# Order of the attention-phase steps: preparation and first query step of head pair 2

A Trainium2 kernel in Tile, reviewed for correctness before it was run.

## The reference

~~~python
import jax, jax.numpy as jnp
from jax import lax
import numpy as np
D_MODEL = 1024
BATCH = 1
SEQ = 512
DEPTH = 1
DEC_BATCH = 1
DEC_SEQ = 64
PAST_LEN = 256
CHUNK = 64
Q_BLOCK = 128
EPS = 1e-6
SSD_HEADS = 8
SSD_HEAD_DIM = 64
SSD_WIDTH = SSD_HEADS * SSD_HEAD_DIM
SSD_GROUPS = 2
D_STATE = 128
CONV_W = 4
CONV_DIM = SSD_WIDTH + 2 * SSD_GROUPS * D_STATE
MLA_HEADS = 8
QK_NOPE = 64
QK_ROPE = 32
V_HEAD = 64
Q_LORA = 256
KV_LORA = 128
MLA_WIDTH = MLA_HEADS * V_HEAD
ROPE_BASE = 10000.0
MIX_WIDTH = SSD_WIDTH + MLA_WIDTH
S_Z = SSD_WIDTH
S_XBC = S_Z + CONV_DIM
S_DT = S_XBC + SSD_HEADS
S_Q = S_DT + Q_LORA
IN_PROJ = S_Q + KV_LORA + QK_ROPE
D_FF = -(-(8 * D_MODEL) // (3 * 256)) * 256
kernel_name = "hybrid_ssd_mla_streaming_step"
def rmsnorm(x, w):
    xf = x.astype(jnp.float32)
    y = xf * lax.rsqrt(jnp.mean(xf * xf, axis=-1, keepdims=True) + EPS)
    return (y * w.astype(jnp.float32)).astype(x.dtype)
def rope_tables(pos):
    inv = 1.0 / (ROPE_BASE ** (jnp.arange(0, QK_ROPE, 2, dtype=jnp.float32) / QK_ROPE))
    ang = pos.astype(jnp.float32)[:, None] * inv[None, :]
    return jnp.cos(ang), jnp.sin(ang)
def apply_rope(x, cos, sin):
    x1, x2 = jnp.split(x.astype(jnp.float32), 2, axis=-1)
    return jnp.concatenate([x1 * cos - x2 * sin, x1 * sin + x2 * cos], axis=-1).astype(x.dtype)
def causal_conv(u, buf, w, b):
    T = u.shape[1]
    up = jnp.concatenate([buf.astype(u.dtype), u], axis=1)
    y = b
    for k in range(CONV_W):
        y = y + up[:, k:k + T] * w[k]
    return jax.nn.silu(y), up[:, -(CONV_W - 1):]
def ssd_scan(xh, dt, A, Bm, Cm, h0):
    b, T = xh.shape[:2]
    L = min(CHUNK, T)
    nc = T // L
    hg = SSD_HEADS // SSD_GROUPS
    f32 = jnp.float32
    def to_chunks(a):
        return jnp.moveaxis(a.reshape((b, nc, L) + a.shape[2:]), 1, 0)
    xc = to_chunks(xh.astype(f32).reshape(b, T, SSD_GROUPS, hg, SSD_HEAD_DIM))
    dtc = to_chunks(dt.reshape(b, T, SSD_GROUPS, hg))
    Bc = to_chunks(Bm.astype(f32))
    Cc = to_chunks(Cm.astype(f32))
    causal = jnp.tril(jnp.ones((L, L), dtype=bool))[None, :, :, None, None]
    A_g = A.reshape(SSD_GROUPS, hg)
    def step(h, inp):
        x, d, Bk, Ck = inp
        cum = jnp.cumsum(d * A_g, axis=1)
        seg = cum[:, :, None] - cum[:, None, :]
        decay = jnp.where(causal, jnp.exp(jnp.where(causal, seg, 0.0)), 0.0)
        cb = jnp.einsum('blgn,bsgn->blsg', Ck, Bk)
        wts = decay * cb[..., None] * d[:, None]
        y = jnp.einsum('blsgh,bsghp->blghp', wts, x)
        y = y + jnp.einsum('blgn,bghpn,blgh->blghp', Ck, h, jnp.exp(cum))
        last = cum[:, -1]
        w_end = jnp.exp(last[:, None] - cum) * d
        h_new = jnp.exp(last)[..., None, None] * h + jnp.einsum('blgh,blghp,blgn->bghpn', w_end, x, Bk)
        return h_new, y
    h_init = h0.astype(f32).reshape(b, SSD_GROUPS, hg, SSD_HEAD_DIM, D_STATE)
    hT, ys = lax.scan(step, h_init, (xc, dtc, Bc, Cc))
    y = jnp.moveaxis(ys, 0, 1).reshape(b, T, SSD_HEADS, SSD_HEAD_DIM)
    return y, hT.reshape(b, SSD_HEADS, SSD_HEAD_DIM, D_STATE).astype(h0.dtype)
def mla_attend(q_lat, q_rope, q_pos, keys_c, keys_r, k_pos):
    b, T = q_lat.shape[:2]
    qb = min(Q_BLOCK, T)
    nb = T // qb
    scale = (QK_NOPE + QK_ROPE) ** -0.5
    k_chunk = k_pos // CHUNK
    def block(args):
        ql, qr, qp = args
        s = (jnp.einsum('bqhl,bkl->bhqk', ql, keys_c, preferred_element_type=jnp.float32)
             + jnp.einsum('bqhr,bkr->bhqk', qr, keys_r, preferred_element_type=jnp.float32))
        mask = k_chunk[None, :] <= (qp // CHUNK)[:, None]
        s = jnp.where(mask, s * scale, -jnp.inf)
        pr = jax.nn.softmax(s, axis=-1).astype(keys_c.dtype)
        return jnp.einsum('bhqk,bkl->bqhl', pr, keys_c)
    def split(a):
        return jnp.moveaxis(a.reshape((b, nb, qb) + a.shape[2:]), 1, 0)
    out = lax.map(block, (split(q_lat), split(q_rope), q_pos.reshape(nb, qb)))
    return jnp.moveaxis(out, 0, 1).reshape(b, T, MLA_HEADS, KV_LORA)
def hybrid_layer(x, ckv_past, krope_past, ssm_h0, conv_buf, p):
    b, T, _ = x.shape
    P = ckv_past.shape[1]
    h = rmsnorm(x, p['norm_mix'])
    proj = h @ p['w_in']
    z = proj[..., :S_Z]
    xbc = proj[..., S_Z:S_XBC]
    dt_raw = proj[..., S_XBC:S_DT]
    cq = proj[..., S_DT:S_Q]
    ckv_raw = proj[..., S_Q:]
    xbc, conv_new = causal_conv(xbc, conv_buf, p['conv_w'], p['conv_b'])
    xs = xbc[..., :SSD_WIDTH]
    Bm = xbc[..., SSD_WIDTH:SSD_WIDTH + SSD_GROUPS * D_STATE].reshape(b, T, SSD_GROUPS, D_STATE)
    Cm = xbc[..., SSD_WIDTH + SSD_GROUPS * D_STATE:].reshape(b, T, SSD_GROUPS, D_STATE)
    dt = jax.nn.softplus(dt_raw.astype(jnp.float32) + p['dt_bias'].astype(jnp.float32))
    A = -jnp.exp(p['a_log'].astype(jnp.float32))
    xh = xs.reshape(b, T, SSD_HEADS, SSD_HEAD_DIM)
    y, h_new = ssd_scan(xh, dt, A, Bm, Cm, ssm_h0)
    y = y + p['d_skip'].astype(jnp.float32)[:, None] * xh.astype(jnp.float32)
    y = y.reshape(b, T, SSD_WIDTH) * jax.nn.silu(z.astype(jnp.float32))
    y_ssd = rmsnorm(y, p['ssd_norm']).astype(x.dtype)
    q_pos = P + jnp.arange(T)
    cos, sin = rope_tables(q_pos)
    q = (rmsnorm(cq, p['q_norm']) @ p['w_uq']).reshape(b, T, MLA_HEADS, QK_NOPE + QK_ROPE)
    q_nope = q[..., :QK_NOPE]
    q_rope = apply_rope(q[..., QK_NOPE:], cos[:, None], sin[:, None])
    c_kv = rmsnorm(ckv_raw[..., :KV_LORA], p['kv_norm'])
    k_rope = apply_rope(ckv_raw[..., KV_LORA:], cos, sin)
    q_lat = jnp.einsum('bthd,lhd->bthl', q_nope, p['w_uk'])
    keys_c = jnp.concatenate([ckv_past.astype(c_kv.dtype), c_kv], axis=1)
    keys_r = jnp.concatenate([krope_past.astype(k_rope.dtype), k_rope], axis=1)
    o_lat = mla_attend(q_lat, q_rope, q_pos, keys_c, keys_r, jnp.arange(P + T))
    o = jnp.einsum('bthl,lhd->bthd', o_lat, p['w_uv']).reshape(b, T, MLA_WIDTH)
    x = x + jnp.concatenate([y_ssd, o], axis=-1) @ p['w_out']
    hf = rmsnorm(x, p['norm_ffn'])
    x = x + (jax.nn.silu(hf @ p['w_gate']) * (hf @ p['w_up'])) @ p['w_down']
    return x, c_kv, k_rope, h_new, conv_new
def setup_inputs(seed: int = 0) -> dict:
    key = jax.random.key(seed)
    ks = jax.random.split(key, 32)
    f32 = jnp.float32
    nrm = lambda k, shape, s: jax.random.normal(k, shape, f32) * s
    gain = lambda k, shape: 1.0 + 0.02 * jax.random.normal(k, shape, f32)
    dt0 = jnp.exp(jax.random.uniform(ks[20], (DEPTH, SSD_HEADS), f32, np.log(1e-3), np.log(1e-1)))
    return {
        "x_prompt": jax.random.normal(ks[0], (BATCH, SEQ, D_MODEL), f32),
        "x_sample": jax.random.normal(ks[1], (DEC_BATCH, DEC_SEQ, D_MODEL), f32),
        "cache_mla_ckv": jax.random.normal(ks[2], (DEPTH, DEC_BATCH, PAST_LEN, KV_LORA), f32),
        "cache_mla_krope": jax.random.normal(ks[3], (DEPTH, DEC_BATCH, PAST_LEN, QK_ROPE), f32),
        "state_ssm": nrm(ks[4], (DEPTH, DEC_BATCH, SSD_HEADS, SSD_HEAD_DIM, D_STATE), 0.1),
        "state_conv": jax.random.normal(ks[5], (DEPTH, DEC_BATCH, CONV_W - 1, CONV_DIM), f32),
        "w_in": nrm(ks[6], (DEPTH, D_MODEL, IN_PROJ), D_MODEL ** -0.5),
        "w_uq": nrm(ks[7], (DEPTH, Q_LORA, MLA_HEADS * (QK_NOPE + QK_ROPE)), Q_LORA ** -0.5),
        "w_uk": nrm(ks[8], (DEPTH, KV_LORA, MLA_HEADS, QK_NOPE), KV_LORA ** -0.5),
        "w_uv": nrm(ks[9], (DEPTH, KV_LORA, MLA_HEADS, V_HEAD), KV_LORA ** -0.5),
        "w_out": nrm(ks[10], (DEPTH, MIX_WIDTH, D_MODEL), MIX_WIDTH ** -0.5),
        "norm_mix": gain(ks[11], (DEPTH, D_MODEL)),
        "q_norm": gain(ks[12], (DEPTH, Q_LORA)),
        "kv_norm": gain(ks[13], (DEPTH, KV_LORA)),
        "ssd_norm": gain(ks[14], (DEPTH, SSD_WIDTH)),
        "conv_w": nrm(ks[15], (DEPTH, CONV_W, CONV_DIM), CONV_W ** -0.5),
        "conv_b": nrm(ks[16], (DEPTH, CONV_DIM), 0.01),
        "dt_bias": dt0 + jnp.log(-jnp.expm1(-dt0)),
        "a_log": jnp.log(jax.random.uniform(ks[17], (DEPTH, SSD_HEADS), f32, 1.0, 16.0)),
        "d_skip": 1.0 + 0.1 * jax.random.normal(ks[18], (DEPTH, SSD_HEADS), f32),
        "norm_ffn": gain(ks[19], (DEPTH, D_MODEL)),
        "w_gate": nrm(ks[21], (DEPTH, D_MODEL, D_FF), D_MODEL ** -0.5),
        "w_up": nrm(ks[22], (DEPTH, D_MODEL, D_FF), D_MODEL ** -0.5),
        "w_down": nrm(ks[23], (DEPTH, D_FF, D_MODEL), D_FF ** -0.5),
        "norm_final": gain(ks[24], (D_MODEL,)),
    }
def reference(x_prompt, x_sample, cache_mla_ckv, cache_mla_krope, state_ssm, state_conv,
              w_in, w_uq, w_uk, w_uv, w_out, norm_mix, q_norm, kv_norm, ssd_norm,
              conv_w, conv_b, dt_bias, a_log, d_skip, norm_ffn, w_gate, w_up, w_down, norm_final):
    xp, xs = x_prompt, x_sample
    bp = xp.shape[0]
    p_ckv, p_kr, p_ssm, p_conv = [], [], [], []
    s_ckv, s_kr, s_ssm, s_conv = [], [], [], []
    for l in range(DEPTH):
        p = {"w_in": w_in[l], "w_uq": w_uq[l], "w_uk": w_uk[l], "w_uv": w_uv[l], "w_out": w_out[l],
             "norm_mix": norm_mix[l], "q_norm": q_norm[l], "kv_norm": kv_norm[l], "ssd_norm": ssd_norm[l],
             "conv_w": conv_w[l], "conv_b": conv_b[l], "dt_bias": dt_bias[l], "a_log": a_log[l],
             "d_skip": d_skip[l], "norm_ffn": norm_ffn[l], "w_gate": w_gate[l], "w_up": w_up[l],
             "w_down": w_down[l]}
        xp, ckv, kr, hs, cb = hybrid_layer(
            xp,
            jnp.zeros((bp, 0, KV_LORA), xp.dtype),
            jnp.zeros((bp, 0, QK_ROPE), xp.dtype),
            jnp.zeros((bp, SSD_HEADS, SSD_HEAD_DIM, D_STATE), state_ssm.dtype),
            jnp.zeros((bp, CONV_W - 1, CONV_DIM), xp.dtype),
            p)
        p_ckv.append(ckv); p_kr.append(kr); p_ssm.append(hs); p_conv.append(cb)
        xs, ckv, kr, hs, cb = hybrid_layer(xs, cache_mla_ckv[l], cache_mla_krope[l], state_ssm[l], state_conv[l], p)
        s_ckv.append(ckv); s_kr.append(kr); s_ssm.append(hs); s_conv.append(cb)
    y_prompt = rmsnorm(xp, norm_final)
    y_sample = rmsnorm(xs, norm_final)
    return (y_prompt, y_sample,
            jnp.stack(p_ckv), jnp.stack(p_kr), jnp.stack(p_ssm), jnp.stack(p_conv),
            jnp.stack(s_ckv), jnp.stack(s_kr), jnp.stack(s_ssm), jnp.stack(s_conv))
_drawn_inputs = setup_inputs
def setup_inputs(seed=0):
    import zlib
    import numpy as np
    out = dict(_drawn_inputs(seed))
    spreads = {}
    factors = {'q_norm': 8.0,
     'kv_norm': 2.739,
     'ssd_norm': 4.772,
     'conv_b': 3.564,
     'norm_ffn': 4.526,
     'norm_final': 8.09,
     'cache_mla_krope': 3.032}
    for name, (base, spread) in spreads.items():
        noise = np.random.default_rng([zlib.crc32(name.encode()), seed]).standard_normal(out[name].shape)
        drawn = base * np.exp(spread * noise) if base else spread * noise
        out[name] = __import__('jax').numpy.asarray(drawn.astype(out[name].dtype))
    for name, factor in factors.items():
        out[name] = (out[name] * factor).astype(out[name].dtype)
    return out
~~~

## The kernel before

This version passed the check below.

Parts that the change does not touch are left out, as marked.

~~~python
from contextlib import ExitStack
import numpy as np
import concourse.bacc as bacc
import concourse.bass as bass
import concourse.tile as tile
from concourse import mybir
from concourse.bass_utils import run_bass_kernel_spmd
from concourse._compat import with_exitstack
F32 = mybir.dt.float32
F32R = mybir.dt.float32r
AF = mybir.ActivationFunctionType
ALU = mybir.AluOpType
AX = mybir.AxisListType.X
PSUM = bass.MemoryType.PSUM
DRAM = bass.MemoryType.DRAM
P = 128
D = 1024
KT = D // P
TP, TS = 512, 64
T = TP + TS
TH = T // 2
PAST = 256
NKEY = T + PAST
H = 8
LQ, LKV = 256, 128
NOPE, ROPE, HD = 64, 32, 64
DFF = 2816
FT = DFF // P
FH = FT // 2
EPS = 1e-6
SCALE = (NOPE + ROPE) ** -0.5
UPW = 3 + TP + 3 + TS
LAST = 18
C_NM, C_NF, C_NL, C_QN, C_KN, C_SN = 0, 8, 16, 24, 26, 27
C_CW, C_CB, C_DS, C_DB, C_AL, C_N = 31, 63, 71, 75, 83, 91
WT_XBC, WT_Z = 0, 8
SM_M = 48
ORDER_CONV = "c3 c6 D c0 c2 U K R c4 c1 c5 c7 Q"
ORDER_SSD = "z0 a4 e4 b4 a0 z2 z1 s4 e0 a1 e1 z3 b0 P g4 s0 a2 g0 b1 s1 v0 v1 e2 a3 e3 g1 p0 b2 q00 k00 k01 q01 p1 k11 s2 b3 s3 g3 g2 k10 q10"
ORDER_ATT = "q11 N S03 y0 y1 y2 S01 S02 S00 S04 S13 y3 T00 X t0 S12 S11 T02 T01 F0 S14 p2 q20 V0 k20 k21 q21 S23 S10 W0 p3 T11 S24 S22 q30 F2 T12 T10 S21 k30 q31 k31 F3 S20 t1 V1 W1 S33 S32 T20 S30 t2 T21 T22 S34 V2 W2 T32 S31 F4 F5 F7 T31 T30 t3 F6 W3 V3"
ORDER_FFN = "O0 O1 Q0 G0 O2 x0 O3 Q1 Q3 O5 x1 Q2 O4 Q4 O6 x2 O7 Q5 x3 Q7 Q6"
@with_exitstack
def hybrid_layer_kernel(ctx: ExitStack, tc: tile.TileContext, a, o):
    nc = tc.nc
    pe, act, dve, pool, sp = nc.tensor, nc.scalar, nc.vector, nc.gpsimd, nc.sync
    def open_pool(name, **kw):
        p = tc.tile_pool(name=name, reuse_waits="tile", **kw)
        return p, p.__enter__()
    def close(p):
        p.__exit__(None, None, None)
    cst = ctx.enter_context(tc.tile_pool(name="cst", bufs=1))
    tpool = ctx.enter_context(tc.tile_pool(name="tpool", bufs=7))
    wpool = ctx.enter_context(tc.tile_pool(name="wpool", bufs=7))
    midp = ctx.enter_context(tc.tile_pool(name="midp", bufs=1))
    cpool = ctx.enter_context(tc.tile_pool(name="cpool", bufs=5))
    a_, apool = open_pool("apool", bufs=4)
    y_, ypool = open_pool("ypool", bufs=4, side="right")
    dpool = ctx.enter_context(tc.tile_pool(name="dpool", bufs=1, space=DRAM))
    psA_, psA = open_pool("psA", bufs=2, space=PSUM)
    def slot(pl, tag, name, **kw):
        return pl.tile([P, 2, T], F32, tag=tag, name=name, **kw)
    def tmp(name, w=T):
        return tpool.tile([P, UPW], F32, tag="t", name=name)[:, :w]
    def halves(ap):
        return ap.rearrange("p (a b) -> p a b", a=2)
    par = cst.tile([P, C_N], F32, name="par")
    act.dma_start(par, a["par"])
    act.preload_act_table_set("natural_log_exp_and_others")
    ident = cst.tile([P, P], F32, name="ident")
    upper = cst.tile([P, P], F32, name="upper")
    ones = cst.tile([P, P], F32, name="ones")
    pool.memset(ones, 1.0)
    epsb = cst.tile([P, 1], F32, name="epsb")
    pool.memset(epsb, EPS)
    nepsb = cst.tile([P, 1], F32, name="nepsb")
    pool.memset(nepsb, -0.5 * EPS)
    def col(c):
        return par[:, c : c + 1]
    wout = [wpool]
    def wslot(wp, name, dt=F32):
        return wp.tile([P, 1024], dt, tag="w", name=name)
    def split_weights(raw, name, wp=None):
        n = raw.shape[1]
        hi, lo = (wslot(wp or wout[0], f"{z}_{name}", F32R)[:, :n] for z in ("wh", "wl"))
        act.copy(hi, raw)
        dve.tensor_tensor(lo, raw, hi.bitcast(F32), ALU.subtract)
        return hi, lo
    def weights(src, n, name):
        raw = wslot(wpool, f"wr_{name}")
        sp.dma_start(raw[:, :n], src)
        return split_weights(raw[:, :n], name)
    def product(ps, terms, n, start=True, stop=True, m=P):
        last = len(terms) - 1
        for k, ((whi, wlo), (xhi, xlo)) in enumerate(terms):
            for i, (w, x) in enumerate(((whi, xhi), (whi, xlo), (wlo, xhi))):
                for hf in range(2):
                    pe.matmul(
                        ps[:m, hf, :n], w, x[:, hf * n : (hf + 1) * n],
                        start=start and k == 0 and i == 0, stop=stop and k == last and i == 2,
                    )
    def wk(w, k, m=P):
        return tuple(z[:, k * m : (k + 1) * m] for z in w)
    def hilo(s):
        r = s.bitcast(F32R)
        return r[:, 0], r[:, 1]
    def split_scaled(s, src, g):
        act.activation(s.bitcast(F32R)[:, 0], src, AF.Copy if g is None else AF.Identity, scale=1.0 if g is None else g)
        if g is None:
            dve.tensor_tensor(s.bitcast(F32R)[:, 1], src, s[:, 0], ALU.subtract)
        else:
            dve.scalar_tensor_tensor(s.bitcast(F32R)[:, 1], src, g, s[:, 0], ALU.mult, ALU.subtract)
    def sum_squares(ssq, src, first):
        if first:
            act.activation(ssq, src, AF.Square)
        else:
            q = tmp("sq", src.shape[1])
            act.activation(q, src, AF.Square)
            dve.tensor_tensor(ssq, ssq, q, ALU.add)
    def mm_tile(name):
        return psA.tile([P, 2, 512], F32, tag="mm", name=name)
    def channel_sums(ssq, ps):
        for hf in range(2):
            pe.matmul(ps[:, hf, :TH], ones, ssq[:, hf * TH : (hf + 1) * TH], start=True, stop=True)
        return ps
    def norm_steps(R, src, n, view=lambda z: z, eps=True):
        w = R.shape[1] if len(R.shape) == 2 else T
        y0, nv, u = (view(tmp(f"nr_{z}", w)) for z in "yvu")
        def first():
            act.activation(y0, src, AF.Ln, scale=1.0 / n, bias=epsb if eps else 0.0)
            dve.tensor_scalar(nv, src, -0.5 / n, -0.5 * EPS if eps else 0.0, ALU.mult, ALU.add)
            act.activation(y0, y0, AF.Exp, scale=-0.5)
            act.activation(u, y0, AF.Square)
        def second():
            dve.tensor_tensor(u, u, nv, ALU.mult)
            dve.scalar_tensor_tensor(R, u, 1.5, y0, ALU.add, ALU.mult)
        return first, second, nv
    def norm_half(R, src, n, view=lambda z: z):
        first, second, nv = norm_steps(R, src, n, view)
        first()
        second()
        return nv
    def norm_factor(R, ps, n):
        norm_half(halves(R), ps[:, :, :TH], n, halves)
    NF = 3
    psS_, psS = open_pool("psS", bufs=1, space=PSUM)
    st_, st = open_pool("st", bufs=3, side="right")
    xs = []
    ssq = tmp("ssq_x")
    R1 = cst.tile([P, T], F32, name="R1")
    R1h = halves(R1)
    pss = [psS.tile([P, 2, 512], F32, name=f"ps_first{i}") for i in range(2)] + [mm_tile("ps_first2")]
    warm = mm_tile("ps_warm")
    for i in range(8):
        pe.matmul(warm[:, 0, :P], ones, ones, start=True, stop=True)
    xsd, bc, sz = (midp.tile([P, 4, T], F32, tag=z, name=z) for z in ("xsd", "bc", "sz"))
    xrs = []
    for k in range(KT):
        xr = (xsd, bc)[k // 4][:, k % 4]
        xrs.append(xr)
        sp.dma_start(xr, a["xT"][:, k])
        wr = st.tile([P, NF * P], F32, tag="raw", name=f"wr_first{k}", bufs=KT)
        wh = st.tile([P, NF * P], F32R, tag="hi", name=f"wh_first{k}")
        wl = st.tile([P, NF * P], F32R, tag="lo", name=f"wl_first{k}")
        sp.dma_start(wr, a["w_first"][:, k])
        s = slot(ypool if k < 4 else apool, "a1" if k < 4 else "a2", f"xs{k}")
        xs.append(hilo(s))
        split_scaled(s, xr, col(C_NM + k))
        (dve.tensor_copy if k == 0 else act.copy)(wh, wr)
        dve.tensor_tensor(wl, wr, wh.bitcast(F32), ALU.subtract)
        sum_squares(ssq, xr, k == 0)
        if k == KT - 1:
            with tc.high_priority(60):
                norm_factor(R1, channel_sums(ssq, mm_tile("ps_norm")), D)
        for i in range(NF):
            product(pss[i], [(wk((wh, wl), i), xs[k])], TH, start=k == 0, stop=k == KT - 1)
    close(st_)
    ck_, ckp = open_pool("ckp", bufs=1, side="right")
    ckv = ckp.tile([P, 2, NKEY], F32R, name="ckv")
    krall = ckp.tile([ROPE, NKEY], F32, name="krall")
    qk_, qkp = open_pool("qkp", bufs=1, side="right")
    qk_bufs = [
        (qkp.tile([100, 2, T], F32, name=f"qs{i}"), qkp.tile([100, 2, NKEY], F32, name=f"ks{i}")) for i in range(2)
    ]
    for z, n, v, k0 in ((0, T, -1e30, 0), (1, NKEY, 1.0, 64)):
        m = qk_bufs[0][z][96:100]
        pool.memset(m, v)
        for sign in (1, -1):
            pool.affine_select(
                out=m, in_=m, pattern=[[0, 2], [sign, n]], compare_op=ALU.is_ge, fill=0.0,
                base=-k0 if sign > 0 else k0 + 63, channel_multiplier=-128 * sign,
            )
        pool.dma_start(qk_bufs[1][z][96:100], m)
    rot_, rotp = open_pool("rotp", bufs=1, side="right")
    ckf = slot(cpool, "c", "ckf").rearrange("p a b -> p (a b)")[:, :NKEY]
    ssy = R1
    sp.dma_start(ident, a["ident"])
    sp.dma_start(ckf[:, T:], a["cache_ckvT"])
    ckr = tmp("ckr")
    dve.tensor_tensor(halves(ckr), pss[0][:, :, :TH], R1h, ALU.mult)
    cq = slot(cpool, "c", "cq")
    cs = slot(cpool, "c", "cos_sin")
    sp.dma_start(cs, a["cos_sin"])
    ssq2, ssk = tmp("ssq2"), tmp("ssk")
    Rq = tmp("Rq")
    for k in range(2):
        dve.tensor_tensor(halves(cq[:, k]), pss[1 + k][:, :, :TH], R1h, ALU.mult)
    close(psS_)
    psB_, psb = open_pool("psB", bufs=2, space=PSUM)
    def small_ps(tag, name):
        return psb.tile([P, 512], F32, tag=tag, name=name)
    def norm_ps():
        return psb.tile([P, 2, 512], F32, tag="nm", name="ps_norm", bufs=1)
    def steps(order, **do):
        for z in order.split():
            do[z[0]](*(int(i) for i in z[1:]))
    def in_tile(t, m=P):
        w = weights(a["w_in"][t][:, : KT * m], KT * m, f"in{t}")
        ps = mm_tile(f"ps_in{t}")
        product(ps, [(wk(w, k, m), xs[k]) for k in range(KT)], TH, m=m)
        return ps[:m, :, :TH]
    k1, k2, kr1, kr2, kt, qt0, qt1 = (
        rotp.tile([P, T], F32, name=z) for z in ("k1", "k2", "kr1", "kr2", "kt", "qt0", "qt1")
    )
    wsm = rotp.tile([P, KT, SM_M], F32, name="w_small")
    sp.dma_start(wsm, a["w_small"])
    dve.tensor_tensor(wsm, wsm, par[:, C_NM : C_NM + KT].unsqueeze(2).to_broadcast([P, KT, SM_M]), ALU.mult)
    pss_ = mm_tile("ps_small")[:, 0, :TH]
    for k in range(KT):
        for hf in range(2):
            pe.matmul(
                pss_[64 * hf : 64 * hf + SM_M], wsm[:, k], xrs[k][:, hf * TH : (hf + 1) * TH],
                start=k == 0, stop=k == KT - 1,
            )
    for hf in range(2):
        cols = slice(hf * TH, (hf + 1) * TH)
        for z, r0, n in ((k1, 0, 24), (k2, 32, 16)):
            r = slice(64 * hf + r0, 64 * hf + r0 + n)
            dve.tensor_tensor(z[0:n, cols], pss_[r], R1[r, cols], ALU.mult)
    sum_squares(ssk, ckr, True)
    for k in range(2):
# ... lines 241 to 256 left out
    NCH = 5
    NC8 = NCH * H
    g1 = lambda name, w=NC8: ckp.tile([P, w], F32, name=name)
# ... lines 260 to 262 left out
    cumT = ckp.tile([NC8, P], F32, name="cumT")
    cumD = dpool.tile([NC8, P], F32, name="cumD")
# ... lines 265 to 299 left out
    hcw = cst.tile([P, 40], F32, name="hcw")
    dve.tensor_scalar(hcw, par[:, C_CW : C_CW + 40], 0.5, None, ALU.mult)
    hist = cst.tile([P, 8, 3], F32, name="hist")
    sp.dma_start(hist, a["state_convT"])
    nconv = cst.tile([P, 8, 6], F32, name="nconv")
# ... lines 305 to 355 left out
    def bank(tag, name):
        return (psq if tag == "sc" else psh).tile([P, 512], F32, tag=tag, name=name, bufs={"sc": 3, "pp": 3, "hm": 2}[tag])
# ... lines 358 to 376 left out
    hs = sd.tile([P, 512], F32, tag="hT", name="h_s0", bufs=3)
# ... lines 378 to 380 left out
    def chunk_a(c):
        L = P if c < 4 else TS
        t0 = c * P
        tk = slice(t0, t0 + L)
        cb = sd.tile([P, H, P], F32, tag="cumb", name=f"cumb{c}")
        sp.dma_start(cb, cumD[c * H : c * H + H].unsqueeze(0).to_broadcast([P, H, P]))
        el = sd.tile([P, H], F32, tag="el", name=f"el{c}")
        act.activation(el, cb[:, :, L - 1], AF.Exp)
        ecp = sd.tile([P, 4, P], F32, tag="ecp", name=f"ecp{c}")
# ... lines 390 to 395 left out
        xdt = sd.tile([P, 512], F32, tag="xdt", name=f"xdt{c}")
# ... lines 397 to 404 left out
        bt = sd.tile([P, 256], F32, tag="bt", name=f"bt{c}")
        act.copy(bt[:L], pb[:L, :256])
        half[c] = L, tk, cb, ecp, el, xdt, pb, bt
    def chunk_e(c):
# ... lines 409 to 413 left out
        E = sd.tile([P, H, P], F32, tag="E", name=f"E{c}")
# ... lines 415 to 417 left out
        xw = sd.tile([P, 512], F32, tag="xw", name=f"xw{c}")
# ... lines 419 to 449 left out
    def chunk_s(c):
# ... lines 451 to 455 left out
        hn = sd.tile([P, 512], F32, tag="hT", name=f"h_{c}", bufs=3)
# ... lines 457 to 468 left out
    def gate(c):
        L = P if c < 4 else TS
# ... lines 471 to 479 left out
    KTILES = [(i * P, P) for i in range(4)] + [(TP, TS), (T, P), (T + P, P)]
# ... lines 481 to 523 left out
    def soft(p, i, scs, nk):
        n = len(scs)
        mx = ap_.tile([P, 2], F32, tag="mx", name="mx", bufs=4)
        sm = ap_.tile([P, 2], F32, tag="sm", name="sm", bufs=4)
        pr = ap_.tile([P, n, nk], F32, tag=f"pr{i}", name=f"pr_{p}_{i}", bufs=2)
# ... lines 529 to 554 left out
    SBLOCKS = ((0, 0, TS), (1, TS, P), (2, TS + P, P))
    def turn(p, b0):
        bs = ((0,), (1,), (2, 3))[b0]
        w = sum(4 - b for b in bs) * P
        pt = ap_.tile([P, 2, w], F32, tag=f"pt{bs[0]}", name=f"pt{p}_{bs[0]}")
# ... lines 560 to 567 left out
    def turn_s(p):
        pt = ap_.tile([P, 3 * P], F32, tag="pts", name=f"pts{p}")
# ... lines 570 to 625 left out
    def load_x2():
        for i2, tag in enumerate(("bc", "sz")):
            z = midp.tile([P, 4, T], F32, tag=tag, name=f"x2_{i2}")
# ... lines 629 to 632 left out
    steps(
        ORDER_ATT, g=gate, N=norm_y, y=cat_tile, X=load_x2, S=scores, T=turn, t=turn_s, V=values, W=values_s,
        F=lambda t: out_tile((0,), t), **pairs,
    )
# ... lines 637 to 640 left out
    w2pool = ctx.enter_context(tc.tile_pool(name="w2pool", bufs=11, reuse_waits="tile"))
    xop = ctx.enter_context(tc.tile_pool(name="xop", bufs=1, reuse_waits="tile"))
    fz = midp.tile([P, 4, T], F32, tag="xsd", name="fz")
# ... lines 644 to 647 left out
    def x_operands(kp):
        last = len(xops) == 3
        if last:
            close(y_)
            pl = ctx.enter_context(tc.tile_pool(name="xop_last", bufs=1, reuse_waits="tile"))
        z = (pl if last else xop).tile([P, 2, 7, TH], F32, name=f"xop{kp}")
# ... lines 654 to 698 left out
    KPS = tuple(int(z[1]) for z in ORDER_FFN.split() if z[0] == "x")
    PRODUCTS = (("A11", XB11), ("A12", XB21), ("S4", XB22), ("A22", XT4), ("S1", XT1), ("S2", XT2), ("S3", XT3))
# ... lines 701 to 712 left out
    HC = [slice(hf * TH, (hf + 1) * TH) for hf in range(2)]
# ... lines 714 to 720 left out
    ORDER = (1, 6, 2, 5, 3, 7, 4)
# ... lines 722 to 758 left out
    def pair_operands(k):
        b = raw_pair[k]
        if len(pair_tiles) < 2:
            pair_tiles.append(midp.tile([P, 4, T], F32, tag=("bc", "sz")[len(pair_tiles)], name=f"pair{k}"))
# ... lines 763 to 809 left out
    acc = [dpool.tile([KT, P, T], F32, name=f"acc{i}") for i in range(2)]
# ... lines 811 to 835 left out
    DOWN = {
        1: (0, 4, "B11"), 2: (0, 5, "B21"), 3: (1, 6, "B22"), 4: (0, 1, "T4"), 5: (1, 0, "T1"), 6: (1, 4, "T2"), 7: (1, 2, "T3"),
    }
    def down_steps(fs, m):
# ... lines 840 to 873 left out
        L, R = HC
        t0, t1 = 2 * m + 1, 2 * m
        def put(out, ps, sign=1.0):
            (act.copy(out, ps) if sign > 0 else act.mul(out, ps, sign))
        def send(i, out, src):
            pool.dma_start(out, src, accum_op=ALU.add)
        def m1():
            product_of(1, x)
            put(dd, x)
            send(0, acc[0][t0][:, L], dd)
        def m6():
            product_of(6, x, True)
# ... lines 886 to 892 left out
        def m5():
            product_of(5, x, True)
            put(db[:, R], x, -1.0)
            send(0, acc[0][t1], db)
        def m4():
            product_of(4, z, True)
            put(dc[:, L], z)
            send(1, acc[1][t1], dc)
        def m3():
            product_of(3, x, True)
            put(da[:, R], x)
            send(1, acc[1][t0], da)
        return m1, (m4, m3), (m6, m7, m2, m5)
    CUTS = (0, 2, 6, 10, 14, LAST, FT)
    PAIRED = range(2, LAST)
    PARTS = tuple(range(i, j) for i, j in zip(CUTS, CUTS[1:]))
# ... lines 909 to 943 left out
    for i2, tag in enumerate(("bc", "sz")):
        x2t[i2] = z = midp.tile([P, 4, T], F32, tag=tag, name=f"sum_{i2}")
# ... lines 946 to 951 left out
    NL = len(prev)
# ... lines 953 to 974 left out
    SENDS = ((2, sp), (3, act), (4, sp), (5, act), (0, sp), (6, act), (7, sp), (1, act))
    def send(i, t, n, q):
        q.dma_start(o["yT"][:, t : t + n, parts[i]], x2t[t // 4][:, t % 4 : t % 4 + n, parts[i]])
    POOLS = ((), (0, 1))
    ORDERS = ((0, 4, 1, 5, 2, 3, 6, 7), (0, 2, 3, 1, 4, 5, 6, 7))
    OUTS = {3: (0, 1), 4: (2, 3), 5: (4,), 6: (5,), 7: (6, 7)}
# ... lines 981 to 983 left out
    for t in range(KT):
# ... lines 985 to 1000 left out
        elif t > 1:
            dve.tensor_tensor(sql[:, parts[0]], sql[:, parts[0]], z, ALU.add)
    W1 = parts[1].stop - parts[1].start
    BL = [slice(b, b + P) for b in range(0, W1, P)]
    def token_sums(ps, x, start, stop):
# ... lines 1006 to 1010 left out
    with tc.manual_schedule(engines={pe.engine, dve.engine, pool.engine, act.engine}):
# ... lines 1012 to 1021 left out
        for t in range(KT):
# ... lines 1023 to 1028 left out
            if t == 2:
                second()
                act.copy(R3[:, parts[0]], pn0)
            q.append(tmp("sq", W1))
            act.activation(q[t], x2[t][:, parts[1]], AF.Square)
            if t < KT - 1:
# ... lines 1035 to 1040 left out
        token_sums(pn1, q[KT - 1], False, True)
        Rt, diag = tmp("Rt", len(BL)), tmp("diag", W1)
        first, second, _ = norm_steps(Rt, pn1, D, eps=False)
        first()
# ... lines 1045 to 1069 left out
def issue_in_order(tc, nc):
    engines = {"PE": nc.tensor, "DVE": nc.vector, "ACT": nc.scalar, "POOL": nc.gpsimd, "SP": nc.sync}
    info = mybir.DependencyInfo(mybir.DependencyClass.NoSync, mybir.DependencyReason.DATA)
    for name, text in ISSUE.items():
        made = [i for i in nc.cur_bb.bb.instructions if i.engine == engines[name].engine]
        order = list(_places(text))
        for a, b in zip(order, order[1:]):
            tc.add_manual_dep(made[b], made[a].name, info, reason="issue order")
ISSUE = {
# ... lines 1079 to 1165 left out
def _tables():
# ... lines 1167 to 1170 left out
    return np.tile(cs, (H, 1, 1))
def _layout(v):
# ... lines 1173 to 1217 left out
    ins["par"] = c(np.concatenate([
# ... lines 1219 to 1222 left out
        np.tile(f("dt_bias")[0], (P, 1)), np.tile(f("a_log")[0], (P, 1)),
# ... lines 1224 to 1228 left out
_OUTS = {
    "yT": (P, KT, T), "ckvT": (LKV, T), "kropeT": (ROPE, T), "ssm_pT": (P, 512), "ssm_sT": (P, 512), "convT": (P, 8, 6),
}
def kernel(**inputs):
    ins = _layout(inputs)
    nc = bacc.Bacc("TRN2", target_bir_lowering=False, num_devices=1)
    a = {n: nc.dram_tensor(f"in_{n}", z.shape, mybir.dt.from_np(z.dtype), kind="ExternalInput").ap() for n, z in ins.items()}
    o = {n: nc.dram_tensor(f"out_{n}", s, F32, kind="ExternalOutput").ap() for n, s in _OUTS.items()}
# ... lines 1237 to 1249 left out
~~~

## The change

The attention phase is driven by a step string that alternates projections, scores, transposes and value products of four head pairs. The change brings the preparation of pair 2 and its first query step forward, to directly after the last score block of pair 0. The query buffer that pair 0 used is free by then, so the pair 2 projection can fill engine time before the pair 1 scores and the first transposes. The arithmetic and the set of steps stay the same.

~~~diff
--- before.py
+++ after.py
@@ -36,9 +36,9 @@
 WT_XBC, WT_Z = 0, 8
 SM_M = 48
 ORDER_CONV = "c3 c6 D c0 c2 U K R c4 c1 c5 c7 Q"
 ORDER_SSD = "z0 a4 e4 b4 a0 z2 z1 s4 e0 a1 e1 z3 b0 P g4 s0 a2 g0 b1 s1 v0 v1 e2 a3 e3 g1 p0 b2 q00 k00 k01 q01 p1 k11 s2 b3 s3 g3 g2 k10 q10"
-ORDER_ATT = "q11 N S03 y0 y1 y2 S01 S02 S00 S04 S13 y3 T00 X t0 S12 S11 T02 T01 F0 S14 p2 q20 V0 k20 k21 q21 S23 S10 W0 p3 T11 S24 S22 q30 F2 T12 T10 S21 k30 q31 k31 F3 S20 t1 V1 W1 S33 S32 T20 S30 t2 T21 T22 S34 V2 W2 T32 S31 F4 F5 F7 T31 T30 t3 F6 W3 V3"
+ORDER_ATT = "q11 N S03 y0 y1 y2 S01 S02 S00 S04 p2 q20 S13 y3 T00 X t0 S12 S11 T02 T01 F0 S14 V0 k20 k21 q21 S23 S10 W0 p3 T11 S24 S22 q30 F2 T12 T10 S21 k30 q31 k31 F3 S20 t1 V1 W1 S33 S32 T20 S30 t2 T21 T22 S34 V2 W2 T32 S31 F4 F5 F7 T31 T30 t3 F6 W3 V3"
 ORDER_FFN = "O0 O1 Q0 G0 O2 x0 O3 Q1 Q3 O5 x1 Q2 O4 Q4 O6 x2 O7 Q5 x3 Q7 Q6"
 @with_exitstack
 def hybrid_layer_kernel(ctx: ExitStack, tc: tile.TileContext, a, o):
     nc = tc.nc
~~~

## The check

The check is the build for the chip, then a run in the instruction-level simulator with its race detector on. The run must end, and the outputs must be finite and agree with the reference within bounds. The ways it can end:

A. it passes
B. a data race: two accesses to the same memory (SBUF, PSUM or DRAM) that nothing orders, a PSUM bank conflict among them
C. a semaphore race: a wait that different increments can meet, or an increment or clear that is not ordered with a wait and can change what the wait sees
D. deadlock or hang: instructions wait on each other for ever, whether the build finds the cycle, the simulator stops, or the run times out
E. NaN or inf turns up in an output or on the way
F. wrong values: finite, but they differ from the reference by more than the check allows
G. a read of memory that was never written or still holds another tile's data, or an access out of bounds
H. the build refuses the kernel: no space, an operand or instruction that the hardware rules do not allow, or a check of the builder such as low-precision accumulation
I. the chip stops the program with an error

## The review, before the run

The only edit moves `p2 q20` in `ORDER_ATT` from behind `S14` to behind `S04`. Both strings hold the same steps, so each engine should still get the same number of instructions. What changes is the order in which they are made.

**Query and key buffers.** `qk_bufs` has two (`qs`, `ks`) sets, which pairs apparently use by parity, so `p2 q20` would overwrite what `S00` to `S04` read. All five (`S03`, `S01`, `S02`, `S00`, `S04`) still come before `q20`. Tile sees read before write and orders the two. The pair 1 scores would read the other set. `k20` and `k21` did not move. Moving `q20` one score earlier would be wrong; this place is the earliest legal one.

**Weight slots.** `wpool` has 7 slots of tag `w`, and a load through `weights` takes raw, hi and lo. `F0` now falls while the pair 2 weights are live. The existing `p3 ... q30 F2 ... k30 q31 k31 F3` has the same overlap for pair 3, so it fits. Pair 1's last query step `q11` is already past.

**Scratch and constants.** `tpool` has 7 slots. `q20` now runs between `N` and `y3`, so a norm factor held over `y0` to `y3` could coincide with its temporaries. One extra live slot is plausible and affordable. `q31` runs much later, so the query latents must stay live under both orders.

**`X` and midp.** `load_x2` takes the tags `bc` and `sz`, with one buffer each. Nothing visible ties pair 2 to these, and their earlier readers are unchanged.

**PSUM.** Tiles of one tag take their banks in code order. Tile orders each reuse, so a bank conflict or race is unlikely. Numerics are the same.

**Pinned issue order: the place that deserves the least trust.** `issue_in_order` builds `made = [i for i in nc.cur_bb.bb.instructions if i.engine == engines[name].engine]`. It then chains `tc.add_manual_dep(made[b], made[a].name, info, reason="issue order")` over the places listed in `ISSUE`. Those places are positions in creation order, not names of steps. The edit changes creation order and `ISSUE` is not touched.

Outside the moved span the positions still agree, because the totals agree. Inside it they do not. Suppose `p2 q20` makes n instructions on an engine. Everything from `S13` through `S14` then moves n places later, and `p2 q20` takes the first n positions of the span.

A two-latent-tile, three-term, one-half query product would make n about 6 on PE. ACT and DVE would shift by a different count. The table's rearrangements were made for the old instructions and now land on others.

A pin that once let an independent score matmul pass a transpose may now put a later accumulation matmul before its `start` matmul. It may also put a reader before its producer, or one tile's first write ahead of an older tile of the same tag. Unequal shifts also break agreement between engines: PE may be pinned to wait on an ACT evacuation that ACT's pin places behind work needing a later PE product.

The true dependencies from Tile remain, so a contradicting pin does not give wrong data. It closes a cycle, and the scheduler finds no ready instruction. The table occupies nearly ninety lines for at most five engines, so it is unlikely to be the identity over ten moved-across steps. If it is sparse there, the change passes.

**Other failures.** Races need a missing dependency. The manual edges are `NoSync`, but they only add order. No shape or operand changes, so a build refusal over operands is unlikely. No new uninitialised read appears.

Chances: A 0.27, B 0.02, C 0.01, D 0.61, E 0.01, F 0.03, G 0.02, H 0.02, I 0.01.

Forecast: D

## The result

The version deadlocked.

~~~text
DeadlockException: Deadlock detected!
Tile x2_1_2069 (needed by I-2070, InstDMACopy from kernel.py::629) is waiting for a slot of tag 'sz' of pool 'midp' (bufs=1); all of that tag's slots are held by sz_114.
Tile ps_k0_0_1802 (needed by I-1803, InstMatmult from kernel.py::364) is waiting for a slot of tag 'hm' of pool 'psH' (bufs=2); all of that tag's slots are held by ps_q0_0_1793, ps_v6_1693.
If the tiles on a line above must be live at the same time, raise bufs= for their tag or give some of them another tag.
  line 1237, in kernel: with tile.TileContext(nc, schedule_with_timeline_sim=True) as tc:
~~~

## Why

The edited line is `ORDER_ATT`: `p2 q20` now stands before `S13 y3 T00 X t0 S12 S11 T02 T01 F0 S14`, eleven steps it used to follow. The steps are the same, but the order in which their instructions are made is not.

That order matters because of `issue_in_order`. It collects `made = [i for i in nc.cur_bb.bb.instructions if i.engine == engines[name].engine]` for each engine and chains `tc.add_manual_dep(made[b], made[a].name, info, reason="issue order")` over the places in `ISSUE`. A place is an index into that list. `ISSUE` was not edited.

Take an engine on which the eleven steps make m instructions and `p2 q20` makes n. The first n places of the span, where the eleven steps used to begin, now name `p2 q20`. Every instruction of the eleven steps lies n places later. If m and n are both above zero, the same table pins other instructions there.

The tiles in the message, in code order:

- `sz_114` is made by the `midp.tile` line before the first loop over `k`.
- `ps_v6_1693` and `ps_q0_0_1793` follow. The latter name fits `q00` of `ORDER_SSD`.
- `ps_k0_0_1802` comes next and fits `k00`, directly after `q00`.
- `x2_1_2069` is last. Line 629 follows the shown head of `load_x2`, which is step `X` of `ORDER_ATT`.

The waits run as follows. `ps_k0_0_1802` needs one of the two `hm` slots, and both are held by the older `ps_v6_1693` and `ps_q0_0_1793`. `x2_1_2069` needs the single `sz` slot, still held by `sz_114`, so some accessor of `sz` has not been scheduled.

The `q00`/`k00` wait lies in `ORDER_SSD`, which the edit does not touch. The version before got past it with the same two `hm` buffers. Tiles of one tag take slots in code order, and data dependencies point to earlier code. So something made later must be required ahead of something older. A slot wait alone can demand it where a held tile is still read after the next claim on its tag, but the code of the phase named here is unchanged. In the code printed, the pins of `issue_in_order` are the edges through which the edit can reach that phase.

The message fits. The `x2_1` load stands at its slot while a projection of `ORDER_SSD` is still stuck. If a queue's pins now put that load ahead of work that an accessor of `sz_114` needs, `sz_114` is never released. A hoist meant for the `F0` weight load, now landing on an `X` load, could do this.

Not settled: the text of `ISSUE`, `_places`, the queue that issues the `x2` loads, and what holds back the last accessors of `ps_v6_1693`, `ps_q0_0_1793` and `sz_114`. The message lists two slot waits, not the whole cycle. `x2_1` may be a link in it, or only a load waiting in its normal place.

No repair is shown. The smallest one that the evidence supports is to put `p2 q20` back behind `S14`; that is the version before, which passed. To keep both the new order and the old pins, `ISSUE` must be renumbered for every engine on which m and n are above zero: within the span an old place of the eleven steps becomes itself plus n, and an old place of `p2 q20` becomes itself minus m. This is not run. It restores the old pins, but the slot order of shared tags would still follow the new code order, so it could still deadlock.

Raising `bufs=` for `hm` or `sz`, as the tool suggests, is also not run. It would treat slots that sufficed before and leave the wrong pins in place.

## On a chip

The build stops with `DeadlockException`, so no program reaches a chip. If a program with such an order were emitted, the engines would be expected to wait on each other for ever: the Trainium skill's "Debugging Trainium Hangs" page names unsatisfiable dependencies or semaphore waits as a cause of hangs. No chip run is shown.

## The review in hindsight

The forecast was right. The deciding step was reading what `ISSUE` refers to: "Those places are positions in creation order, not names of steps. The edit changes creation order and `ISSUE` is not touched." From there it argued that the true dependencies remain, so a contradicting pin closes a cycle and does not give wrong data.

One check was not reopened. Under `X` and midp it wrote "Nothing visible ties pair 2 to these, and their earlier readers are unchanged." Nothing printed contradicts that for data dependencies, but by its own later argument `X` lies in the moved span, so the places of its loads change wherever `p2 q20` issues on the same queue. The tags `bc` and `sz` with one buffer each made a misplaced load dangerous, and `sz` is one of the two tags in the message.

Its guesses at the mechanism, such as an accumulation matmul before its `start` matmul, named no phase outside the moved span. The message shows the stall reaching back into `ORDER_SSD`. A small slip: it counted "ten moved-across steps", and there are eleven.

## What to carry to other kernels

When a kernel pins its issue order by instruction index, a reordering of the code that makes the instructions is also an edit of that table. Check for each engine whether the places in the moved span still name the instructions they were meant for. A slot named in a deadlock message may lie in a phase the edit never touched; if that phase built before with the same buffers, look for edges from later code before raising `bufs=`.
